# A change to a kernel

A Trainium2 kernel in Tile. Each change is traced through the code before it is run; then its result is given, and at the end why.

## The inputs

From the reference program:

~~~python
D_MODEL = 1024
BATCH = 1
SEQ = 512
DEPTH = 1
PLE_DIM = 256
D_FF = 2816
MLA_HEADS = 8
MLA_NOPE = 64
MLA_ROPE = 32
MLA_QK = MLA_NOPE + MLA_ROPE
MLA_V = 64
MLA_Q_RANK = 256
MLA_KV_RANK = 128
ROPE_THETA = 10000.0
DIFF_HEADS = 4
DIFF_QK = 64
DIFF_V = 2 * DIFF_QK
MIX_WIDTH = MLA_HEADS * MLA_V + DIFF_HEADS * DIFF_V
IN_SIZES = (MLA_Q_RANK, MLA_KV_RANK, MLA_ROPE,
            DIFF_HEADS * 2 * DIFF_QK, DIFF_HEADS * 2 * DIFF_QK, DIFF_HEADS * DIFF_V)
N_IN = sum(IN_SIZES)
IN_OFFSETS = [int(v) for v in np.cumsum(IN_SIZES)[:-1]]
Q_BLOCK = 128
EPS = 1e-6
CHUNK = 64
N_META = 16
HEAD_DIM = 64
ROPE_DIM = HEAD_DIM // 4
ROPE_THETA_2 = 500000.0
SB_HEADS = 8
DSA_HEADS = 8
KV_LATENT = 128
NOPE_DIM = HEAD_DIM - ROPE_DIM
IDX_HEADS = 8
IDX_DIM = 64
TOPK_MAX = 256
N_GROUPS = 4
EXP_PER_GROUP = 8
N_EXPERTS = N_GROUPS * EXP_PER_GROUP
TOP_E = 2
D_EXPERT = 512
EXPERT_BLOCK = 128
NORM_EPS = 1e-6
SB_W = SB_HEADS * HEAD_DIM
DSA_W = DSA_HEADS * HEAD_DIM
def setup_inputs(seed=0):
    out = dict(first_inputs(seed))
    for name, value in second_inputs(seed + 1).items():
        if name != "x":
            out[name + "_2"] = value
    return out
def setup_inputs(seed=0):
    import zlib
    import numpy as np
    out = dict(_drawn_inputs(seed))
    spreads = {}
    factors = {'g_ffn1': 2.9,
     'g_q_lat': 8.0,
     'g_kv_lat': 4.904,
     'g_mla_q': 8.0,
     'g_mla_k': 7.337,
     'g_diff_q': 3.609,
     'g_diff_k': 3.032,
     'g_diff_sub': 3.057,
     'g_ffn2': 3.96,
     'g_ple_in': 6.951,
     'b_ple_gate': 6.067,
     'g_ple_out': 3.373,
     'norm_mix_g_2': 3.454,
     'b_group_2': 48.168,
     'b_router_2': 41.064,
     'norm_final_g_2': 8.1,
     'norm_ffn_g_2': 8.0}
    for name, (base, spread) in spreads.items():
        noise = np.random.default_rng([zlib.crc32(name.encode()), seed]).standard_normal(out[name].shape)
        drawn = base * np.exp(spread * noise) if base else spread * noise
        out[name] = __import__('jax').numpy.asarray(drawn.astype(out[name].dtype))
    for name, factor in factors.items():
        out[name] = (out[name] * factor).astype(out[name].dtype)
    return out
~~~

## The kernel

This version passes the check below. Parts that the changes do not touch are left out, as marked.

~~~python
import math
import numpy as np
import concourse.bass as bass
import concourse.tile as tile
from concourse import mybir
F32 = mybir.dt.float32
F32R = mybir.dt.float32r
I32 = mybir.dt.int32
AF = mybir.ActivationFunctionType
OP = mybir.AluOpType
AX = mybir.AxisListType
PSUM = bass.MemoryType.PSUM
P = 128
T = 512
D = 1024
KC = D // P
FF = 2816
NFC = FF // P
PARTS = (8, 8, 6)
EPS = 1e-6
# ... lines 21 to 27 stand in the diff
CAP = 64
NE = 32
MARK = -3.0e38
NONE = -2.0e38
HD = 4
LAMBDA_INIT = 0.8 - 0.6 * math.exp(0.0)
def _a(w, cols):
    w = np.take(np.asarray(w), cols, axis=1)
# ... lines 36 to 44 left out
def _col(v):
    return np.ascontiguousarray(np.asarray(v).reshape(-1, P).T)
# ... lines 47 to 50 left out
def layout(inp):
    g = {k: np.asarray(v) for k, v in inp.items()}
    L = {}
    L["xT"] = np.ascontiguousarray(g["x"][0].T.reshape(KC, P, T))
    L["pT"] = np.ascontiguousarray(g["p"][0, 0].T.reshape(2, P, T))
    ar = np.arange
    for n in ("1", "2"):
# ... lines 58 to 63 left out
        for kc in PARTS:
            rows.append(_pad1024(_a(wd[k0 * P : (k0 + kc) * P], ar(D))))
            k0 += kc
# ... lines 67 to 88 left out
    kn = np.concatenate([h * 128 + ar(64) for h in range(HM)])
    L["w_kvup"] = np.ascontiguousarray(np.concatenate([wkv[:, kn], wkv[:, kn + 64]], axis=1)[None])
# ... lines 91 to 113 left out
    ang = np.arange(T, dtype=np.float32)[None, :] * inv[:, None]
# ... lines 115 to 123 left out
def _layout2(g, L):
    ar = np.arange
    p = ar(P)
    L["metaT"] = g["meta_tokens_2"].T.reshape(KC, P, NM).transpose(1, 0, 2).reshape(P, KC * NM)
# ... lines 128 to 140 left out
    L["w_ukv"] = np.concatenate([uk.reshape(P, 512), uv.reshape(P, 512)], axis=1)[None]
# ... lines 142 to 189 left out
class HL:
    def __init__(self, hi, lo):
        self.t = (hi, lo)
    def __getitem__(self, key):
        r, i, c = key
        return self.t[i][r, c]
class Prog:
    def __init__(self, tc, I, O, dbg=None, cap=CAP):
        self.tc, self.nc, self.I, self.O, self.dbg = tc, tc.nc, I, O, dbg or {}
# ... lines 199 to 211 left out
            tc.tile_pool(name="ps", bufs=NS, space=PSUM) as self.ps,
# ... lines 213 to 232 left out
    def U(self, name, w=512, dt=F32):
        return (self.ub if name in SHORT else self.ua).tile([P, w], dt, name=name, tag="u")
    def HL(self, name, w=512):
        return HL(self.U(name + "h", w, F32R), self.U(name + "l", w, F32R))
# ... lines 237 to 241 left out
        return self.ps.tile([P, 512], F32, name="pss", tag="s")
    def PT(self):
        return self.pt.tile([P, 512], F32, name="pst", tag="t")
    def setup(self):
        nc, I, base = self.nc, self.I, self.base
        self.g1 = base.tile([P, 82], F32, name="g1")
        nc.sync.dma_start(self.g1, I["g1"])
        self.h = [base.tile([P, T], F32, name=f"h{m}") for m in range(KC)]
# ... lines 250 to 257 left out
    def setup2(self):
        nc, I, base = self.nc, self.I, self.base
# ... lines 260 to 271 left out
        nc.vector.tensor_reduce(acc, sq.rearrange("p (k m) -> p m k", m=NM), axis=AX.X, op=OP.add)
# ... lines 273 to 275 left out
        ps = self.PT()
        nc.tensor.matmul(ps[:NM, 0:1], acc, self.ones, start=True, stop=True)
        v = self.S("mv", 1)
        nc.vector.tensor_scalar(v[:NM], ps[:NM, 0:1], 1.0 / D, EPS, op0=OP.mult, op1=OP.add)
# ... lines 280 to 283 left out
        nc.scalar.copy(self.rbm, ps[:, 16:32])
# ... lines 285 to 294 left out
    def split(self, hl, src, scale=None, rows=slice(0, P), cols=slice(None), lo=None):
        nc = self.nc
        hi, low = hl[rows, 0, cols], hl[rows, 1, cols]
        if scale is None:
            nc.scalar.activation(hi, src, AF.Copy)
            (lo or nc.vector).tensor_sub(low, src, hi.bitcast(F32))
        else:
            nc.scalar.activation(hi, src, AF.Identity, scale=scale)
            nc.vector.scalar_tensor_tensor(low, src, scale, hi.bitcast(F32), op0=OP.mult, op1=OP.subtract)
    def mm3(self, ps, whi, wlo, xhi, xlo, first, last):
        mm = self.nc.tensor.matmul
        mm(ps, whi, xhi, start=first, stop=False)
        mm(ps, whi, xlo, start=False, stop=False)
        mm(ps, wlo, xhi, start=False, stop=last)
    def gemm(self, ps, w, xs, kc, o=0, stride=P, cols=slice(None)):
        a = slice(None)
        for k in range(kc):
            c = slice(o + k * stride, o + k * stride + P)
            self.mm3(ps, w[:, 0, c], w[:, 1, c], xs[k][a, 0, cols], xs[k][a, 1, cols], k == 0, k == kc - 1)
# ... lines 314 to 321 left out
    def rstd(self, acc, n, name):
        nc = self.nc
        ps = self.PT()
# ... lines 325 to 327 left out
        nc.vector.tensor_scalar(v, ps[:, :4], 1.0 / n, EPS, op0=OP.mult, op1=OP.add)
# ... lines 329 to 332 left out
        ps = self.PT()
# ... lines 334 to 336 left out
    def bc2(self, r, w, o):
        nc = self.nc
        e = self.U("bce")
        nc.vector.tensor_copy(e.rearrange("p (i a b) -> p i a b", i=4, a=2),
                              r.rearrange("p (i w) -> p i w", i=4)[:, :, o : o + 2].unsqueeze(3).to_broadcast([P, 4, 2, 64]))
        ps = self.PT()
# ... lines 343 to 345 left out
    def bcast(self, r, name):
        rb = self.U(f"rb_{name}")
        self.nc.scalar.copy(rb, self.bc1(r))
        return rb
    def row_rstd(self, items):
        nc = self.nc
        w = 2 * len(items)
        ps = self.PT()
# ... lines 354 to 361 left out
        nc.vector.tensor_scalar(v, ps[:, : 4 * w], EPS, None, op0=OP.add)
# ... lines 363 to 365 left out
    def norm_prep(self, m, gcol, xs, acc, meta=False):
        nc = self.nc
        o = NM if meta else 0
        hl = self.HL(f"xs{m}", T + o)
        self.split(hl, self.h[m], scale=self.g1[:, gcol + m : gcol + m + 1], cols=slice(o, T + o))
# ... lines 371 to 376 left out
    def ffn(self, n, xs, rb_of, after):
        nc, I = self.nc, self.I
# ... lines 379 to 381 left out
        for part, kc in enumerate(PARTS):
            hid = []
            for _ in range(kc):
# ... lines 385 to 397 left out
                hl = self.HL(f"hid{c}")
                self.split(hl, t2)
                hid.append(hl)
                c += 1
            for m in range(KC):
                w = self.wload(I[f"w_d{n}"][wd], kc * P)
                wd += 1
                py = self.PT()
                self.gemm(py, w, hid, kc)
                nc.vector.scalar_tensor_tensor(self.h[m], py, 0.5, self.h[m], op0=OP.mult, op1=OP.add)
                if part == len(PARTS) - 1 and after is not None:
                    after(m)
    def transposes(self, dst, src, n=4):
        ps = self.PT()
        for i in range(n):
            self.nc.tensor.transpose(ps[:, i * P : (i + 1) * P], src[:, i * P : (i + 1) * P], self.ident)
        self.nc.scalar.copy(dst, ps)
    def block1(self):
        nc, I = self.nc, self.I
        mm = nc.tensor.matmul
# ... lines 418 to 453 left out
        Y_, q_, k_, vd, L_, M_, oT = {}, {}, {}, {}, {}, {}, [None] * 8
# ... lines 455 to 466 left out
        def mark(key, lag=0.0):
            done[key] = self.clock + lag
# ... lines 469 to 545 left out
        def t_wo(w, half, m2, after=None):
# ... lines 547 to 556 left out
        def need(key):
            while key not in done or self.clock < done[key]:
                yield None
        def diff_n(h):
            yield from need(("qk", h))
            r = L_["qk", h]
            for y, o, g, d, n in ((Y_[h][0], 0, gd[:, h : h + 1], q_, "dq"), (Y_[h][1], 2, self.g1[:, GDK : GDK + 1], k_, "dk")):
                t = self.U("dn")
                nc.vector.scalar_tensor_tensor(t, y, g, self.bc2(r, 4, o), op0=OP.mult, op1=OP.mult)
                d[h] = self.HL(n)
                self.split(d[h], t, lo=nc.gpsimd)
                yield 0.4
            del Y_[h]
        def diff_s(h):
# ... lines 571 to 573 left out
            for i in range(4):
                sm, es = [], []
                for e in range(2):
                    ps = self.PS()
                    tk = slice(i * P, (i + 1) * P)
                    r = slice(64 * e, 64 * e + 64)
                    self.mm3(ps, q[r, 0, tk], q[r, 1, tk], k[r, 0, :], k[r, 1, :], True, True)
                    sb = self.U("sb")
                    mn = self.S("mn", 1)
                    nc.vector.tensor_tensor_reduce(out=sb, in0=ps, in1=dist[i], op0=OP.add, op1=OP.min, scale=1.0,
# ... lines 584 to 586 left out
                    nc.scalar.activation(sb, sb, AF.Exp, bias=mn, scale=-(4.0 ** -(h + 1)), accum_out=s)
                    sm.append(s)
                    es.append(sb)
# ... lines 590 to 594 left out
                ai = self.U("ad")
                nc.vector.scalar_tensor_tensor(ai, es[1], cf, es[0], op0=OP.mult, op1=OP.add)
                a.append(ai)
            M_[h] = (a, r1)
        def diff_o(h):
            yield from need(("v", h))
            a, r1 = M_.pop(h)
            po = self.G()
            for j in range(4):
                at = self.U("at")
                self.cols(at, a, j)
                mm(po, vd[h][:, j * P : (j + 1) * P], at, start=j == 0, stop=j == 3)
                yield 1.3
            y = self.U("yo")
            nc.scalar.copy(y, po)
# ... lines 610 to 612 left out
            for i in range(4):
                mm(st[:, i : i + 1], sq[:, i * P : (i + 1) * P], self.cb1[:, 8:9], start=True, stop=True)
# ... lines 615 to 617 left out
            nc.vector.tensor_scalar(m2, m2, EPS, None, op0=OP.add)
# ... lines 619 to 622 left out
        def diff_f(h):
            y, rr = M_.pop(("f", h))
            t = self.U("on")
            nc.vector.scalar_tensor_tensor(t, y, gs[:, 3:4], self.bc1(rr), op0=OP.mult, op1=OP.mult)
            oT[4 + h] = self.HL(f"oT{4 + h}")
            self.split(oT[4 + h], t)
            yield 0.4
        def mla_kr(_):
            yield from need("kr")
# ... lines 632 to 636 left out
            mm(pk, self.cb1[:, 10:138], t, start=True, stop=True)
            krs = self.U("krs")
            nc.scalar.copy(krs, pk)
            L_["kt"] = [[self.HL("kt") for b in range(2)] for e in range(2)]
            for e in range(2):
                r = slice(64 * (1 - e), 64 * (1 - e) + 64)
                for b in range(2):
                    self.split(L_["kt"][e][b], krs[r], rows=r, lo=nc.gpsimd)
            yield 0.8
        def mla_n(p):
            yield from need(("m", p))
            ys, r = Y_.pop(("m", p)), L_["m", p]
            kn = self.U("kn")
            nc.vector.scalar_tensor_tensor(kn, ys[2], self.g1[:, GMKN : GMKN + 1], self.bc2(r, 6, 4), op0=OP.mult, op1=OP.mult)
            yield 0.4
            q_["m", p], k_["m", p] = [], []
            for e in range(2):
                rn, rr = slice(64 * e, 64 * e + 64), slice(64 * (1 - e), 64 * (1 - e) + 64)
                k = L_["kt"][e][p % 2]
                self.split(k, kn[rn], rows=rn, lo=nc.gpsimd)
                t = self.U("mqn")
                nc.vector.scalar_tensor_tensor(t, ys[e], gs[:, e : e + 1], self.bc2(r, 6, 2 * e), op0=OP.mult, op1=OP.mult)
                nc.vector.tensor_tensor(t[rr], t[rr], rtab[rr], op=OP.mult)
                q = self.HL("mq")
                self.split(q, t, lo=nc.gpsimd)
# ... lines 662 to 664 left out
        def mla_s(p):
            sm = self.S("smm", 8)
            aa = []
            for e in range(2):
                q, k = q_["m", p][e], k_["m", p][e]
                a = []
                for i in range(4):
                    ps = self.PS()
                    tk = slice(i * P, (i + 1) * P)
                    self.mm3(ps, q[:, 0, tk], q[:, 1, tk], k[:, 0, :], k[:, 1, :], True, True)
                    mn = self.S("mn", 1)
                    nc.vector.tensor_reduce(mn, ps, axis=AX.X, op=OP.max, negate=True)
                    ai = self.U("am")
                    nc.scalar.activation(ai, ps, AF.Exp, bias=mn, accum_out=sm[:, 2 * i + e : 2 * i + e + 1])
                    a.append(ai)
                    yield 0.65
                aa.append(a)
            r1 = self.S("r1m", 8)
            nc.vector.reciprocal(r1, sm)
            M_["m", p] = (aa, r1)
        def mla_o(p):
            aa, r1 = M_.pop(("m", p))
            po = self.G()
            vm = vd["m", p]
            for j in range(4):
                for e in range(2):
                    at = self.U("at")
                    self.cols(at, aa[e], j)
                    mm(po[64 * e : 64 * e + 64], vm[:, j * P + 64 * e : j * P + 64 * e + 64], at, start=j == 0, stop=j == 3)
                    yield 0.9
            rbh = self.U("rbh")
            nc.scalar.copy(rbh, self.bc2(r1, 2, 0))
            t = self.U("yom")
            nc.vector.tensor_tensor(t, po, rbh, op=OP.mult)
            oT[p] = self.HL(f"oT{p}")
            self.split(oT[p], t)
            yield 0.4
        for k in range(2):
            raw = self.U("praw")
            nc.scalar.dma_start(raw, I["pT"][k])
            hl = self.HL("pT")
            self.split(hl, raw)
# ... lines 707 to 714 left out
        tasks = qkv(1) + qkv(0)[2:] + qkv(2)
        tasks += [(wA[12], lambda w: t_ql(w, 0)), (wA[13], lambda w: t_ql(w, 1)), (wA[14], lambda w: t_kv(w, 0))] + rs("q")
        tasks += a3[:1] + rs("kv") + rb_("q") + a3[1:2] + rb_("kv") + [(wA[15], lambda w: t_kr(w, 0))] + a3[2:]
        tasks += [(I["w_kvup"][0], lambda w: t_wkv(w, 0))]
        tasks += mla(0) + mla(1) + [(I["w_pp"][0], lambda w: t_ple(w, 0))] + mla(2) + mla(3) + [(I["w_pp"][1], lambda w: t_ple(w, 1))]
        tasks += [(I["w_out"][1, m2], lambda w, m2=m2: t_wo(w, 1, m2)) for m2 in range(4)]
        def attention():
            yield from diff_n(0)
            yield from diff_n(1)
            for h in range(4):
# ... lines 725 to 727 left out
                yield from self.zip_(*s)
# ... lines 729 to 737 left out
            for p in range(4):
                yield from self.zip_(mla_s(p), diff_o(3) if p == 0 else mla_o(p - 1))
# ... lines 740 to 745 left out
        self.merge(attention(), self.stream(tasks), 100.0, 140.0)
# ... lines 747 to 763 left out
        for m in range(KC):
# ... lines 765 to 773 left out
            nc.vector.tensor_tensor(self.h[m], self.h[m], u, op=OP.add)
            self.norm_prep(m, 58, self.xs, self.acc5, meta=True)
        self.dump("h1", self.h)
    def stream(self, tasks):
        ws = {}
        def load(i):
            while i < len(tasks) and tasks[i][0] is None:
                i += 1
            if i < len(tasks) and i not in ws:
                ws[i] = self.wload(tasks[i][0])
        load(0)
        for i, (ap, f) in enumerate(tasks):
# ... lines 786 to 788 left out
            yield from f(ws.pop(i, None))
    @staticmethod
    def zip_(*gens):
        gens = list(gens)
        while gens:
            for g in list(gens):
                try:
                    yield next(g)
                except StopIteration:
                    gens.remove(g)
# ... lines 799 to 820 left out
    def cols(self, at, a, j):
        ps = self.PT()
        for i in range(4):
            self.nc.tensor.transpose(ps[:, i * P : (i + 1) * P], a[i][:, j * P : (j + 1) * P], self.ident)
        if j % 2:
            self.nc.scalar.copy(at, ps)
        else:
            self.nc.vector.tensor_copy(at, ps)
    def rope2(self, y, cols, out):
        nc = self.nc
        n = cols.stop - cols.start
        for o, e in ((0, n),) if n <= 512 else ((0, n // 2), (n // 2, n)):
# ... lines 833 to 838 left out
            nc.vector.tensor_tensor(out[:, o:e], out[:, o:e], t, op=OP.add)
    def mixer2(self):
        nc, I = self.nc, self.I
        mm = nc.tensor.matmul
# ... lines 843 to 846 left out
        nc.scalar.copy(rbx[:, NM:], self.bc1(self.rstd(self.acc5, D, "mix2")))
# ... lines 848 to 853 left out
        def mark(key, lag=2.0):
            done[key] = self.clock + lag
        def need(key):
            while key not in done or self.clock < done[key]:
                yield None
        def proj(w, keys=False):
            if not keys:
                ps = self.G()
                for k in range(KC):
                    c = slice(k * P, k * P + P)
                    self.mm3(ps, w[:, 0, c], w[:, 1, c], xs[k][:, 0, NM:], xs[k][:, 1, NM:], k == 0, k == KC - 1)
                    if k % 2:
                        yield 1.3
                y = self.U("y2")
# ... lines 868 to 871 left out
            for o in (0, HF):
                ps = self.G()[:, :HF]
                cs = slice(o, o + HF)
                for k in range(KC):
                    c = slice(k * P, k * P + P)
                    self.mm3(ps, w[:, 0, c], w[:, 1, c], xs[k][:, 0, cs], xs[k][:, 1, cs], k == 0, k == KC - 1)
# ... lines 878 to 881 left out
        def t_kk(w, _):
            yield from proj(w, True)
            L_["ykk"] = L_["y"]
            mark("kk", 1.0)
        def t_qi(w, c):
            yield from proj(w)
            L_["yqi", c] = L_["y"]
            mark(("qi", c), 1.0)
        vmn = self.U("vmn")
        zms, ems = self.U("zms"), self.U("ems")
        qa_, kp_, va, yaf = {}, {}, {}, {}
        def t_qa(w, p):
            yield from proj(w)
            qa_[p] = self.HL("qa")
            self.split(qa_[p], L_["y"], scale=0.125)
        def t_ka(w, p):
            yield from proj(w, True)
            y = L_["y"]
            kp_[p] = self.HL("kp")
            self.split(kp_[p], y[:, NM:], lo=nc.gpsimd)
# ... lines 902 to 908 left out
            mark(("ka", p))
        def t_va(w, p):
            yield from proj(w, True)
            y = L_["y"]
            kam2 = L_.pop(("kam", p))
            ps = self.PT()
            self.mm3(ps, kam2[:, :128], kam2[:, 128:], qa_[p][:, 0, :], qa_[p][:, 1, :], True, True)
            r = slice(32 * p, 32 * p + 32)
            nc.scalar.copy(zms[r], ps[r])
            yield 0.65
            va[p] = self.U("va")
            self.transposes(va[p], y[:, NM:])
            ps = self.PT()
            nc.tensor.transpose(ps[:NM, :P], y[:, :NM], self.ident)
            nc.scalar.copy(vmn[:NM, p * P : p * P + P], ps[:NM, :P])
            mark(("va", p))
            yield 0.6
        vh, kh_, qp_ = [], {}, {}
        def t_ckv(w, _):
            yield from proj(w, True)
            L_["ckv"] = self.HL("ckv", TK)
            self.split(L_["ckv"], L_["y"])
        def t_ukv(wu, _):
            ckv = L_.pop("ckv")
            for p in range(4):
                kh = self.HL("kh", TK)
                pc = slice(p * P, p * P + P)
                for o in (0, HF):
                    cs = slice(o, o + HF)
                    ps = self.G()[:, :HF]
                    self.mm3(ps, wu[:, 0, pc], wu[:, 1, pc], ckv[:, 0, cs], ckv[:, 1, cs], True, False)
                    mm(ps, self.cb2[:, 256:384], kk[:, cs], start=False, stop=True)
                    self.split(kh, ps, cols=cs)
                    yield 0.8
                kh_[p] = kh
            for j in range(5):
                cs = slice(NM + j * P, NM + j * P + P) if j < 4 else slice(0, NM)
                n = P if j < 4 else NM
                ps = self.G()[:n]
                self.mm3(ps, ckv[:, 0, cs], ckv[:, 1, cs], wu[:, 0, 512:], wu[:, 1, 512:], True, True)
                t = self.U("vh")
# ... lines 950 to 955 stand in the diff
            q = self.U("yqb2")
            self.rope2(y, slice(NM, TK), q)
            qp_[p] = self.HL("qp")
            self.split(qp_[p], q, scale=-0.125)
            mark(("qb", p))
            yield 0.9
        gt, zs, z = {}, [], [None] * 8
# ... lines 963 to 967 left out
        def t_up(w, b, m2):
            while len((ya, yb)[b]) < 4:
                yield None
            for c in range(2):
# ... lines 972 to 975 left out
                g = gt.pop(m)
                t = self.U("zz")
                nc.vector.scalar_tensor_tensor(t, g, 1.0, ps, op0=OP.add, op1=OP.mult)
# ... lines 979 to 981 left out
                else:
                    nc.vector.tensor_add(z[m], z[m], g)
                    hl = self.HL("z")
                    self.split(hl, z[m])
# ... lines 986 to 988 left out
        ki = self.HL("ki", TK)
# ... lines 990 to 993 left out
        def idx():
            yield from need("kk")
            self.rope2(L_["ykk"], slice(0, TK), kk)
            yield 0.9
            for e in range(2):
                self.split(ki, kk[:64], rows=slice(64 * e, 64 * e + 64))
            ps = self.PT()
            for i in range(4):
# ... lines 1002 to 1014 stand in the diff
                    for e in range(2):
                        h = 2 * c + e
                        r = slice(64 * e, 64 * e + 64)
# ... lines 1018 to 1024 stand in the diff
                            nc.vector.tensor_scalar(mk[i], rl[:, :n], wc, None, op0=OP.mult)
# ... lines 1026 to 1031 stand in the diff
                if "score" in self.dbg:
                    nc.sync.dma_start(self.dbg["score"][i][:, :n], mk[i])
        def topk():
            for i in (3, 2, 1, 0):
                n = NK[i]
                for _ in range(16):
                    m8 = self.S("m8", 8)
                    nc.vector.max(out=m8, in_=mk[i])
# ... lines 1040 to 1042 left out
                nc.vector.memset(mk[i][:64, n - 64 : n], 1.0e30)
        tk_ = topk()
        def rank(n):
            for _ in range(n):
                next(tk_, None)
        cr = self.cr
        mask = self.cb2[:, 0:128]
# ... lines 1050 to 1067 stand in the diff
            for g in GR:
# ... lines 1069 to 1075 stand in the diff
                nc.scalar.activation(t, t, AF.Ln, bias=self.ones)
                nc.vector.scalar_tensor_tensor(t, z[:, :w], 0.0, t, op0=OP.max, op1=OP.add)
                dmask(t, g)
                if w == 512:
                    s = self.HL("spl")
                    hi, lo = s[:, 0, :], s[:, 1, :]
                else:
                    s = self.U("splz", 512, F32R)
# ... lines 1084 to 1086 left out
                for j in g:
                    c = slice(OFF[j], OFF[j] + T - j * P)
                    spl[h, j] = (hi[:, c], lo[:, c])
                yield w * 0.00128
        def sb_b(h):
            p, e = h // 2, h % 2
            for g in ((1, 3), (2,), (0,)):
                w = W[g]
# ... lines 1095 to 1112 stand in the diff
                for j in range(4):
                    for s in range(2):
                        mm(em[:, j * P :], cr[:, NB + 112 - 16 * h : NB + 240 - 16 * h], spl[h, j][s],
                           start=e == 0 and j == 0 and s == 0, stop=e == 1 and j == 3 and s == 1)
                yield 1.1
            r = slice(32 * p, 32 * p + 32)
            nc.vector.tensor_tensor(ems[r], em[r], zms[r], op=OP.add)
        def sb_o(p):
            yield from need(("va", p))
            po = self.G()
            for j in range(4):
                for e in range(2):
                    mm(po[64 * e : 64 * e + 64, j * P :], va[p][:, j * P + 64 * e : j * P + 64 * e + 64], aa.pop((2 * p + e, j)),
                       start=j == 0, stop=j == 3)
            yield 2.2
            yaf[p] = self.U("yaf")
            nc.scalar.copy(yaf[p], po)
            for j in range(4):
# ... lines 1131 to 1136 stand in the diff
            nc.scalar.activation(t, t, AF.Ln, bias=self.ones)
            nc.vector.scalar_tensor_tensor(t, zms, 0.0, t, op0=OP.max, op1=OP.add)
            sm_ = self.HL("spmh")
            self.split(sm_, t)
            rep, bm = self.U("rep"), self.U("bm")
            nc.sync.dma_start(rep[:NM, :P], I["c_rep"])
            nc.sync.dma_start(bm, I["c_bm"])
            ps = self.PT()
            mm(ps, rep[:NM, :P], vmn[:NM], start=True, stop=True)
            vm = self.HL("vmh")
            t = self.U("vmt")
            nc.vector.tensor_tensor(t, ps, bm, op=OP.mult)
            self.split(vm, t)
            L_["vm"], L_["spm"] = vm, sm_
            yield 0.9
        def sb_meta2():
            em = self.PT()
            sm_ = L_["spm"]
            for s in range(2):
                mm(em, cr[:, TRM : TRM + P], sm_[:, s, :], start=s == 0, stop=s == 1)
            t = self.U("am")
            nc.vector.tensor_tensor(t, em, ems, op=OP.add)
            nc.scalar.activation(t, t, AF.Exp)
            am = self.HL("amh")
            self.split(am, t)
            L_["am"] = am
            yield 0.5
        def sb_out():
            am, vm = L_.pop("am"), L_.pop("vm")
            for p in range(4):
                pc = slice(p * P, p * P + P)
                ps = self.PT()
                self.mm3(ps, vm[:, 0, pc], vm[:, 1, pc], am[:, 0, :], am[:, 1, :], True, True)
                t = self.U("yat")
                nc.vector.tensor_tensor(t, ps, yaf[p], op=OP.add)
                hl = self.HL("ya")
                self.split(hl, t)
                ya.append(hl)
                yield 0.7
            self.dump("ya", [t[:, 0, :].bitcast(F32) for t in ya])
# ... lines 1177 to 1182 stand in the diff
            for e in range(2):
                r = slice(64 * e, 64 * e + 64)
                al = []
                for i in (3, 2, 1, 0):
                    n = NK[i]
                    tk = slice(i * P, i * P + P)
                    sb = self.U("sbb", TK)
                    mn = None
                    for o, e_ in segs(n):
                        ps = self.PS()[:, : e_ - o]
                        self.mm3(ps, qp[r, 0, tk], qp[r, 1, tk], kh[r, 0, o:e_], kh[r, 1, o:e_], True, True)
                        m2 = self.S("mn", 1)
                        nc.vector.tensor_tensor_reduce(out=sb[:, o:e_], in0=ps, in1=mk[i][:, o:e_], op0=OP.add, op1=OP.min,
                                                       scale=1.0, scalar=3.0e38 if mn is None else mn, accum_out=m2)
                        mn = m2
                    nc.scalar.activation(sb[:, :n], sb[:, :n], AF.Exp, bias=mn, scale=-1.0,
                                         accum_out=sm[:, 2 * i + e : 2 * i + e + 1])
                    al.insert(0, sb)
# ... lines 1201 to 1205 left out
        def ds_o(p):
            al_, r1 = D_.pop(p)
            po = self.G()
            for j in (4, 0, 1, 2, 3):
                for e in range(2):
# ... lines 1211 to 1213 left out
                    at = self.U("at")
                    if j == 4:
                        for i in range(4):
                            nc.tensor.transpose(pt[:NM, i * P : i * P + P], al_[e][i][:, :NM], self.ident)
                        nc.vector.tensor_copy(at[:NM], pt[:NM])
                        mm(po[pr], vh[4][:NM, pc], at[:NM], start=True, stop=False)
                        yield 0.8
                        continue
                    nq = T - j * P
                    for i in range(j, 4):
                        nc.tensor.transpose(pt[:, (i - j) * P : (i - j + 1) * P], al_[e][i][:, NM + j * P : NM + j * P + P], self.ident)
                    if e:
                        nc.vector.tensor_copy(at[:, :nq], pt[:, :nq])
                    else:
                        nc.scalar.copy(at[:, :nq], pt[:, :nq])
                    mm(po[pr, j * P :], vh[j][:, pc], at[:, :nq], start=False, stop=j == 3)
                    yield 0.9 - 0.2 * j
            rbh = self.U("rbh")
            nc.scalar.copy(rbh, self.bc2(r1, 2, 0))
            yo = self.U("yob")
            nc.vector.tensor_tensor(yo, po, rbh, op=OP.mult)
            hl = self.HL("yb")
            self.split(hl, yo)
            yb.append(hl)
            yield 0.4
        def attention():
# ... lines 1240 to 1242 left out
            for h in range(8):
# ... lines 1244 to 1249 left out
                for d in self.zip_(*g):
# ... lines 1251 to 1255 left out
            yield from self.zip_(sb_sum(3), sb_o(3))
# ... lines 1257 to 1259 left out
            for p in range(4):
                g = [ds_o(p)]
                if p < 3:
                    g.insert(0, ds_s(p + 1))
                if p == 0:
                    g.append(sb_out())
                yield from self.zip_(*g)
            self.dump("yb", [t[:, 0, :].bitcast(F32) for t in yb])
        W2, WU = I["w2A"], I["w_up"]
# ... lines 1269 to 1276 stand in the diff
        self.merge(attention(), self.stream(tasks), 135.0, 180.0)
        self.zs = zs
        self.ups = lambda: self.stream(ups(1))
    def mixer2_out(self):
        nc, I = self.nc, self.I
        mm = nc.tensor.matmul
        self.cm = self.U("cm")
        nc.sync.dma_start(self.cm[:, :420], I["c_moe"][:, :420])
# ... lines 1285 to 1296 left out
        def logits(m):
            for i in range(4):
                tk = slice(i * P, i * P + P)
                mm(self.lps[:, 36 * i : 36 * i + 36], hg[m][:, tk], wrt[:, 36 * m : 36 * m + 36],
# ... lines 1301 to 1306 left out
        def rows(pt):
            hl = self.HL("uh")
            self.split(hl, pt)
            self.uh.append(hl)
        def sums(a, first):
            for i in range(4):
                mm(self.st[:, i : i + 1], a[:, i * P : i * P + P], self.ones, start=first and i == 0, stop=not first and i == 3)
        def gemm(ps, w, ks):
            for k in ks:
                c = slice(k * P, k * P + P)
                z = self.zs[k]
                self.mm3(ps, w[:, 0, c], w[:, 1, c], z[:, 0, :], z[:, 1, :], k == 0, k == KC - 1)
        lead = {}
        for m in range(KC):
# ... lines 1321 to 1326 left out
            for m in (0, 1) if m == 1 else (m,):
# ... lines 1328 to 1338 left out
                nc.vector.scalar_tensor_tensor(self.h[m], ps, 0.5, self.h[m], op0=OP.mult, op1=OP.add)
# ... lines 1340 to 1362 left out
    def experts(self):
        tc, nc, I, cap = self.tc, self.nc, self.I, self.cap
        mm = nc.tensor.matmul
# ... lines 1366 to 1372 left out
        def SM(name):
# ... lines 1374 to 1376 left out
            return spare.pop(0).rearrange("p (i e) -> p i e", i=4)
# ... lines 1378 to 1382 left out
        ts_(v, self.st[:, :4], 1.0 / D, EPS, op0=OP.mult, op1=OP.add)
# ... lines 1384 to 1389 left out
        tt(lg, lg, self.brt.unsqueeze(1).to_broadcast([P, 4, 36]), op=OP.add)
# ... lines 1391 to 1398 left out
        ts_(pen, pen, -1.0, 3.0e38, op0=OP.add, op1=OP.mult)
        tt(elm.rearrange("p i (g e) -> p i g e", g=4), lg[:, :, 4:36].rearrange("p i (g e) -> p i g e", g=4),
           pen.unsqueeze(3).to_broadcast(B5), op=OP.add)
# ... lines 1402 to 1412 left out
        ps = self.PT()
        mm(ps[:, :128], self.cmr[:, 0:128], Mf, start=True, stop=False)
        for i in range(1, 4):
            mm(ps[:, 32 * i : 128], self.cmr[:, 128:256], Mf[:, : 128 - 32 * i], start=False, stop=i == 3)
        rank = ps[:, :128].rearrange("p (i e) -> p i e", i=4)
        rankm = self.rankm = SM("rankm")
        nc.vector.scalar_tensor_tensor(rankm, rank, -4096.0, M.bitcast(F32), op0=OP.add, op1=OP.mult)
        self.dump("rank", [rankm.rearrange("p i e -> p (i e)")])
        def dispatch(g):
# ... lines 1422 to 1433 left out
            for d2 in range(4):
                ps = self.PT()
                for d in (2 * d2, 2 * d2 + 1):
                    for i in range(4):
                        for s in range(2):
                            mm(ps[:, (d % 2) * 256 : (d % 2) * 256 + 256], self.uh[d][:, s, i * P : i * P + P],
# ... lines 1440 to 1443 left out
                else:
                    nc.scalar.copy(t, ps)
                xe.append(t)
                yield
        def gates():
            e2, g0 = self.S("e2"), self.S("g0")
            tt(ge, gl, gm.unsqueeze(2).to_broadcast(B4), op=OP.subtract)
            nc.scalar.activation(ge, ge, AF.Exp)
            red(gsum, ge, axis=AX.X, op=OP.add)
            tt(e2, top[:, :, 1], top[:, :, 0], op=OP.subtract)
            nc.scalar.activation(e2, e2, AF.Exp)
            ts_(e2, e2, 1.0, None, op0=OP.add)
# ... lines 1456 to 1459 left out
            nc.scalar.activation(wa, wa, AF.Exp)
# ... lines 1461 to 1464 left out
        def longest():
            ps = self.PT()
            for i in range(4):
                mm(ps[:, :NE], self.cmr[:, 128:256], M[:, i, :], start=i == 0, stop=i == 3)
# ... lines 1469 to 1472 left out
            self.rv = nc.values_load(cnt[0:1, 0:1], min_val=0, max_val=T)
        def scales(g, ds_):
            ps = self.PT()
            for pr in range(2):
                for i in range(4):
                    o = (i % 2) * 256 + pr * P
                    mm(ps[:, 3 * pr : 3 * pr + 3], ds_[i // 2][:, o : o + P].bitcast(F32), RG[:, i, 2 * g + pr, :],
# ... lines 1480 to 1485 left out
        def up(xe, pr, between):
# ... lines 1487 to 1489 left out
            for o, ps in ((0, pg), (4, pu)):
                for k in range(KC):
                    if k % 2 == 0:
                        between(k // 2)
                    for b in range(2):
                        c = (k % 2) * 256 + pr * P + 64 * b
                        mm(ps[64 * b : 64 * b + 64], xe[k // 2][:, c : c + 64],
# ... lines 1497 to 1511 left out
        def down(hT, wt, sc, pr):
            ys = []
            for n in range(2):
                py = self.PS()
                for k in range(4):
                    for b in range(2):
                        mm(py[64 * b : 64 * b + 64], hT[:, k * P + 64 * b : k * P + 64 * b + 64],
                           wt[8 + 2 * (k // 2) + b][:, (k % 2) * D + n * 512 : (k % 2) * D + n * 512 + 512],
                           start=k == 0, stop=k == 3)
                y = self.HL("ye")
                self.split(y, py, scale=sc[:, 3 * pr + 1 : 3 * pr + 2])
# ... lines 1523 to 1527 left out
        last = None
        for g in range(NE // 4):
            for pr in range(2):
# ... lines 1531 to 1541 left out
                if last is not None:
                    self.combine(*last)
# ... lines 1544 to 1551 left out
                last = down(hT, wt, sc, pr), dT
            if g == 0:
                longest()
            if g == 6:
                self.gfb = [self.U("gfb") for d in range(2)]
                for d in range(2):
# ... lines 1558 to 1560 left out
                    nc.scalar.copy(self.gfb[d], ps)
# ... lines 1562 to 1568 left out
        def turn(n):
            i, d = order[len(banks)]
            ps = n()
            for k in range(4):
                mm(ps[:, k * P : k * P + P], self.h[4 * d + k][:, i * P : i * P + P], self.ident, start=k == 0, stop=False)
# ... lines 1574 to 1577 left out
        self.last = ys, dT
        for n in range(8):
# ... lines 1580 to 1583 left out
            for s in range(2):
                mm(banks[n], dT[:, i * P : i * P + P], ys[d][:, s, :], start=False, stop=s == 1)
        self.final(lambda i, d: banks[4 * d + i])
    def combine(self, ys, dT):
        for m in range(KC):
# ... lines 1589 to 1592 left out
            self.nc.vector.tensor_tensor(self.h[m], self.h[m], ps, op=OP.add)
    def final(self, rows):
# ... lines 1595 to 1599 left out
        for i in range(4):
            v, r = self.S("fv", 1), self.S("fr", 1)
            nc.vector.tensor_tensor(v, ss[:, 2 * i : 2 * i + 1], ss[:, 2 * i + 1 : 2 * i + 2], op=OP.add)
            nc.vector.tensor_scalar(v, v, 1.0 / D, EPS, op0=OP.mult, op1=OP.add)
# ... lines 1604 to 1608 left out
    def overflow(self):
        tc, nc, I, cap = self.tc, self.nc, self.I, self.cap
        mm = nc.tensor.matmul
        ybuf = self.dram.tile([NE * 512, D], F32, name="ybuf")
        rscr = self.dram.tile([NE, P, 4], F32, name="rscr")
        with tc.If(self.rv > cap):
            with tc.tile_pool(name="ow", bufs=1) as ow:
# ... lines 1616 to 1618 left out
                with tc.For_i(0, NE) as ei:
# ... lines 1620 to 1626 left out
                    for b in range(4):
                        rb_ = ow.tile([P, 4], F32, name="rb_")
                        nc.vector.tensor_scalar(rb_, rk, 4096.0 - cap - 128.0 * b, None, op0=OP.add)
# ... lines 1630 to 1633 left out
                        for i in range(4):
                            mm(ps[:, :1], dd[:, i, :].bitcast(F32), self.rn[:, i : i + 1], start=i == 0, stop=i == 3)
# ... lines 1636 to 1638 left out
                        for d2 in range(2):
                            ps = self.PT()
                            for d in range(4):
                                for i in range(4):
                                    for s in range(2):
                                        mm(ps[:, d * P : d * P + P], self.uh[4 * d2 + d][:, s, i * P : i * P + P], dd[:, i, :],
# ... lines 1645 to 1647 left out
                        for o, ps in ((0, pg), (2, pu)):
                            for k in range(KC):
                                mm(ps, xe[:, k, :], wt[o + k // 4][:, (k % 4) * 512 : (k % 4) * 512 + 512],
# ... lines 1651 to 1657 left out
                        for n in range(2):
                            py = self.PS()
                            for k in range(4):
                                mm(py, hT[:, k * P : k * P + P],
# ... lines 1662 to 1714 left out
def kernel(**inputs):
# ... lines 1716 to 1719 left out
    I = {}
    for name, a in arrays.items():
        I[name] = nc.dram_tensor(f"in_{name}", a.shape, mybir.dt.from_np(a.dtype), kind="ExternalInput").ap()
# ... lines 1723 to 1727 left out
~~~

## The check

Each version is built for the chip and then run in the instruction-level simulator with its race detector on. The run must end, and the outputs must be finite and agree with the reference within bounds. A version can fail by a data race, a semaphore race, a deadlock, NaN or inf, wrong values, a read of memory that it has not written, or a refusal by the build. The simulator fills memory that was never written with NaN and refuses most reads of bytes that still belong to an earlier tile. Tile gives a tile its slot at its first write; tiles of one tag take their slots in the order in which the code first writes them, while other ready work may be reordered; a deadlock over slots is found when the kernel is built.

## Change 1, to the kernel above

~~~diff
--- before.py
+++ after.py
@@ -21,7 +21,7 @@
 HM = 8
 NG, NS, NT, NA, NB, NW, NMA, NMB = 3, 3, 2, 41, 27, 3, 6, 6
 LAG = 6.0
-SHORT = set("sbb vh spl splh spll splz sp sa khh khl at rbh yob yah yal hid qah qal kph kpl va ad sb am vd vm yo on bce kn mqn yom dqh dql dkh dkl y".split()) | {
+SHORT = set("sbb vh spl splh spll splz sp sa khh khl at rbh yob yah yal hid qah qal kph kpl va zc ad sb am vd vm yo on bce kn mqn yom dqh dql dkh dkl y".split()) | {
     f"hid{c}{s}" for c in range(NFC) for s in "hl"}
 NM = 16
 TK = T + NM
@@ -950,6 +950,7 @@
                 nc.scalar.copy(t[:n], ps)
                 vh.append(t)
                 yield 0.65
+            mark("kv", 0.0)
         def t_qb(w, p):
             yield from proj(w)
             y = L_["y"]
@@ -1002,13 +1003,16 @@
                 nc.tensor.transpose(ps[:, i * P : i * P + P], kk[:, NM + i * P : NM + i * P + P], self.ident)
             nc.vector.tensor_copy(wi, ps.rearrange("p (i c) -> p i c", i=4)[:, :, 96:104])
             yield 0.5
-            for c in range(4):
+            def prep(c):
                 yield from need(("qi", c))
                 y2 = self.U("yqi2")
                 self.rope2(L_.pop(("yqi", c)), slice(NM, TK), y2)
                 yield 0.9
-                qi = self.HL("qi")
-                self.split(qi, y2)
+                q = self.HL("qi")
+                self.split(q, y2)
+                qi[c] = q
+            def products(c):
+                q = qi.pop(c)
                 for i in (3, 2, 1, 0):
                     n = NK[i]
                     tk = slice(i * P, i * P + P)
@@ -1018,7 +1022,7 @@
                         rl = self.U("relu", TK)
                         for o, oe in segs(n):
                             ps = self.PS()[:, : oe - o]
-                            self.mm3(ps, qi[r, 0, tk], qi[r, 1, tk], ki[r, 0, o:oe], ki[r, 1, o:oe], True, True)
+                            self.mm3(ps, q[r, 0, tk], q[r, 1, tk], ki[r, 0, o:oe], ki[r, 1, o:oe], True, True)
                             nc.scalar.activation(rl[:, o:oe], ps, AF.Relu)
                         wc = wi[:, i, h : h + 1]
                         if h == 0:
@@ -1026,6 +1030,10 @@
                         else:
                             nc.vector.scalar_tensor_tensor(mk[i], rl[:, :n], wc, mk[i], op0=OP.mult, op1=OP.add)
                         yield n * 0.00128
+            qi = {}
+            yield from prep(0)
+            for c in range(4):
+                yield from self.zip_(products(c), *([prep(c + 1)] if c < 3 else []))
             for i in (3, 2, 1, 0):
                 n = NK[i]
                 nc.vector.memset(mk[i][:64, n - 64 : n], NONE)
@@ -1050,18 +1058,18 @@
         GR = ((0,), (1, 3), (2,))
         OFF = {0: 0, 1: 0, 3: 384, 2: 0}
         W = {(0,): 512, (1, 3): 512, (2,): 256}
-        spl, aa = {}, {}
+        spl, aa, zz = {}, {}, {}
         def dmask(t, g):
             if g == (1, 3):
                 t3 = t.rearrange("p (b c) -> p b c", b=4)[:, 0:4:3, :]
                 nc.gpsimd.tensor_tensor(t3, t3, mask.unsqueeze(1).to_broadcast([P, 2, P]), op=OP.mult)
             else:
                 nc.gpsimd.tensor_tensor(t[:, :P], t[:, :P], mask, op=OP.mult)
-        def zmm(z, p, e, j, last):
+        def zmm(z, p, e, j):
             qa, kp = qa_[p], kp_[p]
             r = slice(64 * e, 64 * e + 64)
             kc = slice(j * P, j * P + P)
-            self.mm3(z, kp[r, 0, kc], kp[r, 1, kc], qa[r, 0, j * P :], qa[r, 1, j * P :], True, last)
+            self.mm3(z, kp[r, 0, kc], kp[r, 1, kc], qa[r, 0, j * P :], qa[r, 1, j * P :], True, True)
         def sb_a(h):
             p, e = h // 2, h % 2
             yield from need(("ka", p))
@@ -1069,7 +1077,10 @@
                 w = W[g]
                 z = self.PS()
                 for j in g:
-                    zmm(z[:, OFF[j] : OFF[j] + T - j * P], p, e, j, True)
+                    zmm(z[:, OFF[j] : OFF[j] + T - j * P], p, e, j)
+                zc = self.U("zc")[:, :w]
+                nc.scalar.copy(zc, z[:, :w])
+                zz[h, g] = zc
                 t = self.U("sp")[:, :w]
                 nc.scalar.activation(t, z[:, :w], AF.Abs)
                 nc.scalar.activation(t, t, AF.Exp, scale=-1.0)
@@ -1095,18 +1106,19 @@
                 z = self.PS()
                 for j in g[::-1]:
                     zj = z[:, OFF[j] : OFF[j] + T - j * P]
-                    zmm(zj, p, e, j, False)
-                    for jj in range(3, j - 1, -1):
+                    for jj in range(j, 4):
                         l = cr[:, TRI : TRI + P] if jj == j else cr[:, NEG : NEG + P]
                         for s in range(2):
-                            mm(zj[:, (jj - j) * P :], l, spl[h, jj][s], start=False, stop=jj == j and s == 1)
+                            mm(zj[:, (jj - j) * P :], l, spl[h, jj][s], start=jj == j and s == 0, stop=jj == 3 and s == 1)
                 t = self.U("sa")[:, :w]
-                nc.scalar.activation(t, z[:, :w], AF.Exp)
+                nc.vector.tensor_tensor(t, zz.pop((h, g)), z[:, :w], op=OP.add)
+                nc.scalar.activation(t, t, AF.Exp)
                 dmask(t, g)
                 for j in g:
                     aa[h, j] = t[:, OFF[j] : OFF[j] + T - j * P]
-                yield w * 0.003
+                yield w * 0.002
         def sb_sum(p):
+            yield from need(("va", p))
             em = self.PT()
             for e in range(2):
                 h = 2 * p + e
@@ -1131,6 +1143,7 @@
                 for q in range(2):
                     spl.pop((2 * p + q, j))
         def sb_meta():
+            yield from need(("va", 3))
             t = self.U("spm")
             nc.scalar.activation(t, zms, AF.Abs)
             nc.scalar.activation(t, t, AF.Exp, scale=-1.0)
@@ -1177,6 +1190,7 @@
         D_ = {}
         def ds_s(p):
             yield from need(("qb", p))
+            yield from need("kv")
             qp, kh = qp_[p], kh_[p]
             sm = self.S("smm", 8)
             al_ = []
@@ -1269,8 +1283,8 @@
         tasks = [(W2[0], lambda w: t_kk(w, 0))] + [(W2[1 + c], lambda w, c=c: t_qi(w, c)) for c in range(4)]
         for p in range(4):
             tasks += [(W2[5 + 3 * p + s], lambda w, f=f, p=p: f(w, p)) for s, f in enumerate((t_qa, t_ka, t_va))]
-        tasks += [(W2[17], lambda w: t_ckv(w, 0)), (I["w_ukv"][0], lambda w: t_ukv(w, 0))]
-        tasks += [(W2[18 + p], lambda w, p=p: t_qb(w, p)) for p in range(4)]
+        qb = [(W2[18 + p], lambda w, p=p: t_qb(w, p)) for p in range(4)]
+        tasks += [(W2[17], lambda w: t_ckv(w, 0))] + qb[:1] + [(I["w_ukv"][0], lambda w: t_ukv(w, 0))] + qb[1:]
         gates = lambda b: [(W2[22 + 8 * b + m], lambda w, m=m: t_gate(w, b, m)) for m in range(KC)]
         ups = lambda b: [(WU[b, m2], lambda w, m2=m2: t_up(w, b, m2)) for m2 in range(4)]
         tasks += gates(0) + ups(0) + gates(1)
~~~

### Trace

1. The hunks in order.
- `SHORT` gains `zc`, so `U("zc")` comes from pool `ub`, tag `u`; the constants line has `NB` = 27.
- `t_ukv` ends with `mark("kv", 0.0)`, a trace-time key.
- `idx` splits into `prep(c)` (tiles `yqi2`, `qih`, `qil` in `ua`) and `products(c)`; `qi` becomes a dict; `prep(c + 1)` is zipped with `products(c)`.
- `zz` dict added; `zmm` always ends with `stop=True`.
- `sb_a` copies `z[:, :w]` from PSUM tag `s` to `zc` on ScalarE.
- `sb_b` drops `zmm`, runs `jj` upward with new `start`/`stop`, adds `zc` on VectorE; yield 0.003 becomes 0.002.
- `sb_sum`, `sb_meta`, `ds_s` gain `need` calls.
- Task `qb[0]` moves ahead of `t_ukv`.

2. PSUM bits in `sb_b`. Does a second `start` in one bank spoil an open group? Order of groups: (1, 3), (2,), (0,). For g = (1, 3), `g[::-1]` gives j = 3 first: `zj` = columns 384:512, jj = 3, s = 0 with start, s = 1 with stop. That group is finished. Then j = 1: `zj` = columns 0:384; jj = 1, s = 0 starts and writes all 384 columns (`spl[h, 1]` is T - 128 = 384 wide). The Trainium skill, "PSUM — Partial Sum Buffer", states that such a matmul clears the written-bits of the whole bank but leaves the data. Columns 384:512 keep their sum and no later matmul touches them. jj = 2 adds on 128:384 (256 wide), jj = 3 on 256:384 (128 wide), on bits just set by this group. g = (2,): jj = 2 starts on 0:256, jj = 3 adds on 128:256. g = (0,): jj = 0 starts on 0:512; jj = 1, 2, 3 add from 128, 256, 384. The line `start=jj == j and s == 0` falls on the widest write each time, so every sum is whole.

3. The `stop` flag. `stop=jj == 3 and s == 1` lands on the last matmul of each `zj`, which covers only its last 128 columns. The same PSUM page states that the last-matmul flag has no visible effect. Every column of `z[:, :w]` is written before the VectorE read: 384 + 128 = 512, 256, 512.

4. Values. Before: exp(z + sum of `l` times `spl`) with z recomputed in PSUM. After: `tensor_tensor(t, zz.pop((h, g)), z[:, :w], op=OP.add)` and `Exp` in place. `zc` is fp32, written by `nc.scalar.copy(zc, z[:, :w])` after both `zmm` calls, with the same `OFF` layout and width `w` as in `sb_b`. In `sb_a`, g = (1, 3) writes 0:384 and then 384:512, each group closed before the next. Only the order of additions differs. Keys `(h, g)` are the same three tuples in both functions, and `sb_b(h)` reads `spl[h, jj]`, so all of `sb_a(h)` is traced before it.

5. Operands and neighbours. The add has one SBUF input, one PSUM input and an SBUF output, all fp32 from partition 0: legal on VectorE. The copy sits on ScalarE just before `Abs` of the same `z`. VectorE reads that bank too, in `scalar_tensor_tensor(t, z[:, :w], 0.0, t, ...)`, but it needs `t` from the `Ln` that follows the copy in ScalarE's strict FIFO queue. In `sb_b` VectorE becomes the only reader of the bank. The chain add, `Exp`, `dmask` runs on one tile `t`, whose dependencies Tile tracks.

6. Waits that leave with `zmm` in `sb_b`: reads of `qa_[p]` and `kp_[p]`. Their four `ub` tiles (`qah qal kph kpl`) lose late readers. `kp_` is then last read in `sb_a(2p+1)`, `qa_` there or in `t_va`. No data order hung on those reads.

7. Slots of `ub`. Can `zc` exhaust 27? Per head, `sb_a` leaves `splh`, `spll` twice and `splz` once: 5 tiles, live until `sb_sum`. Added: 3 `zc`, live until `sb_b(h)`. With `sb_a(h+1)` beside `sb_b(h)`, each step of `sb_b(h)` reads and pops one before `sb_a(h+1)` writes its next, so about 3 are live. A worst case late in a pair: `spl` of three heads 15, `sa` up to 6, `zc` 3, `va` 1, next pair's `qa`/`kp` 4, `sp` 1, which is 30. `sb_b` turns each `zc` into one `sa`, and the earlier version kept the old pair's 4 tiles through `sb_b(2p+1)`. The net change is about +3 against -4 at odd heads. The zip of stages is in lines 1240 to 1255 and `merge` in 799 to 820, both left out, so the peak cannot be formed. A slot deadlock stays possible and unshown.

8. `prep` and `products`. `prep(0)` completes and sets `qi[0]`. Trip c = 0: `products(0)` pops `qi[0]` and yields 4 × 2 = 8 times. `prep(1)` yields `None` until `("qi", 1)`, then 0.9, then splits and sets `qi[1]`. `zip_` loops `while gens`, so it ends only when `prep(1)` has ended, which makes `qi.pop(1)` safe. Trip c = 2 repeats this with `prep(3)`; trip c = 3 runs alone. `h = 2 * c + e` uses the argument, and `h == 0` still writes `mk[i]` first. The `ua` load grows by at most 3 tiles of 41, while `yqi` tiles die earlier.

9. Moving `qb[0]`. `t_ckv` splits `L_["y"]` into `L_["ckv"]` within its own task, so `proj` in `t_qb(0)` may rebind `L_["y"]`; `t_ukv` reads `L_.pop("ckv")`. `t_qb` uses `y` and the rope table and no product of `t_ukv`. `ds_s(0)` could now see `("qb", 0)` before `kh_[0]` exists; `yield from need("kv")` closes that, and it also covers `vh[0..4]` for `ds_o`. `t_ukv` reads `kk`, written in `idx` after `need("kk")`; the move puts that read later. `mark` accepts 0.0 as `lag`.

10. The other `need` calls. `sb_sum(p)` reads `zms[r]`, written in `t_va(p)` before `mark(("va", p))`. `sb_meta` reads all of `zms` and `vmn[:NM]`, complete after `t_va(3)`. With shorter yields the attention side may run earlier, and these lines keep the reads behind the writes. The stream tasks up to `t_ukv` wait on no attention result, so the marks arrive; `t_up` waits on `ya`, which comes later.

11. Weighing. No printed line gives a race, a stale read or a wrong sum. The riskiest new access is the accumulation in the shared bank of g = (1, 3), closed by `for j in g[::-1]` finishing j = 3 first and by the start on the full-width write. The open risk is the `ub` slot peak of step 7, partly offset by step 6. The version is expected to pass, with a build-time deadlock as the main alternative.

Verdict before the run: it passes the check (chance of passing: 70 in 100).

### Result

The version passed the check.

## Why change 1 passed

A near version read memory that it had not written, or went out of bounds:

~~~text
RuntimeError: Attempt to read data for sbuf tensor zms_8176 (id: 1216) accessed memory that's potentially conflicting with
  - yqi2_8402 (line 234, 
~~~

From that version to this one:

~~~diff
--- before.py
+++ after.py
@@ -1119,4 +1119,5 @@
                 yield w * 0.002
         def sb_sum(p):
+            yield from need(("va", p))
             em = self.PT()
             for e in range(2):
@@ -1143,4 +1144,5 @@
                     spl.pop((2 * p + q, j))
         def sb_meta():
+            yield from need(("va", 3))
             t = self.U("spm")
             nc.scalar.activation(t, zms, AF.Abs)
~~~

The weakest place was trace order. Tile builds dependencies from the order in which the code is traced, so a read traced before its writer does not wait for that writer. The change alters the pacing of `attention()`: `yield w * 0.003` becomes `yield w * 0.002`, and `prep(c + 1)` is zipped with `products(c)`.

In the printed lines `zms` is written only in `t_va`, by `nc.scalar.copy(zms[r], ps[r])` with `r = slice(32 * p, 32 * p + 32)`. `sb_sum(p)` reads `zms[r]`, and `sb_meta` reads all 128 rows. `yield from need(("va", p))` and `yield from need(("va", 3))` hold both until `mark(("va", p))`, which follows that copy.

The near version lacks these two lines and stops on a read of `zms_8176` in conflict with `yqi2_8402`. Both names are outside `SHORT`, so both come from pool `ua`, tag `u`, and rows not yet written still belonged to the earlier tile. The message names no reader. The printed readers of `zms` are `sb_sum` and `sb_meta`, and the two lines that differ hold exactly these behind `t_va`; which of the two read early is not shown.

The deciding rule is the check's: most reads of bytes that still belong to an earlier tile are refused, and this read of `zms` was. In the starting kernel `sb_sum` and `sb_meta` had no `need`, so likely only the pacing protected `sb_sum(3)` and `sb_meta`. On a chip such a read would take stale values (not run).

The trace in hindsight. The forecast was right. Step 10 decided it: it tied the `zms` reads in `sb_sum` and `sb_meta` to `t_va` and to the new `need` lines. Step 11 ranked the (1, 3) PSUM accumulation as riskiest and omitted `zms`, where the near version broke.

Step 7 rested on left-out scheduling lines. The successful build settles it: the `ub` slots suffice (the line that sizes that pool is left out, so the count of 27 is read from `NB`). Step 8's `ua` estimate and step 9's reading of `kk` in `t_ukv` also rested partly on unseen lines: the successful build shows that the `ua` slots suffice, though not the figure of 3, and the pass shows that `kk` was written before `t_ukv` read it in the simulator. The sums of steps 2 to 4 agreed with the reference there; on a chip they are not run.

To carry over. When a change alters the yields or interleaving of generator stages in a Tile kernel, check every tile that one generator writes and another reads: where the trace order does not already put the write first, the reader needs a trace-time wait such as `need` on a mark set after the write, since a preallocated tile raises no missing-key error.
